# A change to a kernel

A Trainium2 kernel in Tile. Each change is traced through the code before it is run; then its result is given, and at the end why.

## The inputs

From the reference program:

~~~python
D_MODEL = 1024
BATCH = 1
SEQ = 512
DEPTH = 1
CHUNK = 64
D_MIX = D_MODEL
GROUP_W = D_MIX // 4
EPS = 1e-6
SB_HEADS = 4
SB_HEAD_DIM = GROUP_W // SB_HEADS
SB_BLOCK = 128
RG_WIDTH = GROUP_W
RG_BLOCKS = 4
RG_BLOCK_DIM = RG_WIDTH // RG_BLOCKS
RG_CONV = 4
RG_C = 8.0
HG_HEADS = 4
HG_DK = GROUP_W // HG_HEADS
HG_DV = GROUP_W // HG_HEADS
M2_HEADS = 4
M2_HEAD_DIM = GROUP_W // M2_HEADS
M2_GROUPS = 2
M2_STATE = 128
M2_CONV = 4
M2_CONV_DIM = GROUP_W + 2 * M2_GROUPS * M2_STATE
N_EXPERTS = 32
TOP_K = 4
D_FF = D_MODEL
SWIGLU_LIMIT = 7.0
SWIGLU_ALPHA = 1.702
MOE_BLOCK = 128
IN_WIDTHS = ([GROUP_W] * 3
             + [GROUP_W] * 2
             + [GROUP_W] * 4
             + [GROUP_W, M2_CONV_DIM, M2_HEADS])
D_IN = sum(IN_WIDTHS)
kernel_name = "hybrid_sb_rglru_hgrn2_ssd_moe"
_first_inputs = setup_inputs
_narrow_inputs = setup_inputs
~~~

The reference program's inputs, by name, type and shape:

~~~text
x: float32 [1, 512, 1024]
norm_mix_g: float32 [1, 1024]
w_in: float32 [1, 1024, 3332]
sb_norm_g: float32 [1, 256]
rg_conv_w: float32 [1, 4, 256]
rg_conv_b: float32 [1, 256]
rg_wa: float32 [1, 4, 64, 64]
rg_ba: float32 [1, 256]
rg_wx: float32 [1, 4, 64, 64]
rg_bx: float32 [1, 256]
rg_lambda: float32 [1, 256]
rg_norm_g: float32 [1, 256]
hg_lower_bounds: float32 [1, 256]
hg_norm_g: float32 [1, 256]
m2_conv_w: float32 [1, 4, 768]
m2_conv_b: float32 [1, 768]
m2_dt_bias: float32 [1, 4]
m2_a_log: float32 [1, 4]
m2_d: float32 [1, 4]
m2_norm_g: float32 [1, 256]
w_out: float32 [1, 1024, 1024]
norm_ffn_g: float32 [1, 1024]
router_w: float32 [1, 1024, 32]
router_b: float32 [1, 32]
moe_w_gu: float32 [1, 32, 1024, 2048]
moe_b_gu: float32 [1, 32, 2048]
moe_w_down: float32 [1, 32, 1024, 1024]
moe_b_down: float32 [1, 32, 1024]
final_norm_g: float32 [1024]
~~~

## The kernel

This version passes the check below. Parts that the changes do not touch are left out, as marked.

~~~python
import concourse.bass as bass
import concourse.tile as tile
from concourse import mybir
from concourse.bass import ds
from concourse.masks import make_identity
from concourse._compat import with_exitstack
from contextlib import ExitStack
from itertools import islice
import concourse._compat as _compat
def _quiet(msg, *args, **kwargs):
    pass
_compat.warn_once_per_call_stack = _quiet
# ... lines 13 to 17 left out
FR = mybir.dt.float32r
BF = mybir.dt.bfloat16
# ... lines 20 to 22 left out
OP = mybir.AluOpType
PSUM = bass.MemoryType.PSUM
T, D, KD, NT = 512, 1024, 8, 4
EPS = 1e-6
T4 = 17
PAR = [("sb_norm_g", 2), ("rg_conv_w", 8), ("rg_conv_b", 2), ("rg_ba", 2), ("rg_bx", 2),
       ("rg_lambda", 2), ("rg_norm_g", 2), ("hg_lower_bounds", 2), ("hg_norm_g", 2), ("m2_conv_w", 24),
       ("m2_conv_b", 6), ("m2_norm_g", 2), ("norm_ffn_g", 8)]
NE, NHV = 32, 14
LIMIT, ALPHA = 7.0, 1.702
# ... lines 33 to 39 stand in the diff
    nc.vector.tensor_copy(c["identb"], ident[0:64, 0:64])
    it = ra.tile([128, 192], I32, name="it_i")
    nc.gpsimd.iota(it, pattern=[[1, 192]], base=0, channel_multiplier=0)
    iota = c["iota"] = keep.tile([128, 192], F32, name="iota")
    nc.gpsimd.tensor_copy(iota, it)
    pi = keep.tile([128, 1], I32, name="pi_i")
    nc.gpsimd.iota(pi, pattern=[[0, 1]], base=0, channel_multiplier=1)
    pc = c["pc"] = keep.tile([128, 8], F32, name="pc")
# ... lines 48 to 50 left out
    p32 = keep.tile([128, 1], I32, name="p32")
# ... lines 52 to 63 left out
    of = c["onef"] = keep.tile([128, 128], F32, name="onef")
    nc.gpsimd.memset(of, 1.0)
    tris = ra.tile([128, 128], F32, name="tris")
    nc.gpsimd.affine_select(tris, of, pattern=[[1, 128]], compare_op=OP.is_gt, fill=0.0, base=0, channel_multiplier=-1)
    c["trib"] = keep.tile([128, 128], BF, name="trib")
    nc.gpsimd.tensor_copy(c["trib"], tris)
    c["tri3"] = keep.tile([32, 3, 32], F32, name="tri3")
    nc.gpsimd.tensor_copy(c["tri3"], tris[0:32, None, 0:32].to_broadcast([32, 3, 32]))
    c["rb"] = keep.tile([128, NE], F32, name="rb")
    nc.sync.dma_start(c["rb"], a["router_b"].to_broadcast([128, NE]))
    c["gB"] = ra.tile([128, D], F32, name="gB")
    nc.sync.dma_start(c["gB"], a["norm_ffn_g"].to_broadcast([128, D]))
# ... lines 76 to 94 stand in the diff
        g.tensor_copy(bgu[:, cols], b)
        g.tensor_tensor(b, b, bgu[:, cols], op=OP.subtract)
        g.tensor_copy(bgu[32:64, cols], b[32:64, :])
# ... lines 98 to 106 stand in the diff
    if q < 8:
        nc.sync.dma_start(w, a["moe_w_gu"][0, esl, 128 * q:128 * q + 128, :].rearrange("e p f -> p (e f)"))
    else:
        q -= 8
        src = a["moe_w_down"][0, esl, 256 * q:256 * q + 256, :].rearrange("e (p j) f -> p (e j) f", j=2)
        nc.sync.dma_start(w.rearrange("p (j f) -> p j f", j=2), src)
    return w
def moe_prefetch(nc, ring, a):
    return [moe_chunk(nc, ring, a, None, q) for q in range(RING)]
class Router:
    def __init__(r, tc, a, acc, mp, tb, ra, c, hg, s2p):
        r.s2p = s2p
        r.hg = hg
        r.tc, r.nc, r.a, r.acc, r.mp, r.tb, r.ra, r.c = tc, tc.nc, a, acc, mp, tb, ra, c
# ... lines 121 to 130 left out
        rt = tb
# ... lines 132 to 145 left out
    def bank(r):
        return r.mp.tile([128, 512], F32, name="m")
    def rstd_a(r, o, i_, scale):
        r.nc.scalar.activation(o, i_, AF.Ln, bias=r.eps, scale=scale)
        r.nc.scalar.activation(o, o, AF.Exp, scale=-0.5)
    def rstd_b(r, o, i_, scale, tmp):
        nc = r.nc
        nc.vector.tensor_scalar(i_, i_, scale, EPS, op0=OP.mult, op1=OP.add)
# ... lines 154 to 157 left out
    def tile(r, i):
        nc, c = r.nc, r.c
        h = r.acc[:, i, :]
        hT = r.ra.tile([128, KD, 128], F32, name="hT")
        hg = r.hg[:, 1024 * (i % 2):1024 * (i % 2) + 1024]
# ... lines 163 to 168 left out
                nc.tensor.transpose(p[:, 128 * k:128 * k + 128], h[:, 512 * b + 128 * k:512 * b + 128 * k + 128], c["ident"])
# ... lines 170 to 175 left out
        nc.scalar.activation(xh, h, AF.Square, accum_out=r.ssq[:, i:i + 1])
# ... lines 177 to 197 left out
        nc.scalar.activation(xh, hg, AF.Copy, scale=ri)
# ... lines 199 to 209 left out
    def tables(r):
        nc, c, rt = r.nc, r.c, r.tb
# ... lines 212 to 218 left out
        pt = r.bank()
        for i in range(NT):
            nc.tensor.transpose(pt[0:32, 128 * i:128 * i + 128], r.pm[:, i, :], c["ident"])
        sc = r.sc = rt.tile([96, 8], F32, name="sc")
# ... lines 223 to 228 left out
        PM = r.PM = rt.tile([96, NTB], F32, name="PM")
# ... lines 230 to 241 left out
    def more(r):
        nc, c, rt = r.nc, r.c, r.tb
        pc, iota, pk, PM, sc = c["pc"], c["iota"], r.pk, r.PM, r.sc
        cnt, kc, rank, cap, ov, nb, st, t0 = (sc[:, i:i + 1] for i in range(8))
# ... lines 246 to 258 left out
        nc.vector.tensor_scalar(t0, rank, 1.0, 32.0, op0=OP.is_equal, op1=OP.mult)
        nc.vector.scalar_tensor_tensor(cap, cap, 64.0, t0, op0=OP.add, op1=OP.add)
# ... lines 261 to 304 left out
        nc.vector.tensor_tensor(r.posP[:, :, 32:64], p[:, 0:128].rearrange("p (i r) -> p i r", r=32),
                                ob[:, None, :].to_broadcast([128, NT, 32]), op=OP.subtract)
        yield
    def bdown(r):
        nc = r.nc
        for i in range(NT):
            ps_ = [r.bank(), r.bank()]
            for dh in range(2):
                nc.tensor.matmul(ps_[dh], r.gmT[:, 128 * i:128 * i + 128], r.c["bd"][:, 512 * dh:512 * dh + 512],
                                 start=True, stop=True)
            for dh in range(2):
                o = r.acc[:, i, 512 * dh:512 * dh + 512]
# ... lines 317 to 323 stand in the diff
    def bank():
        return mp.tile([128, 512], F32, name="m")
    sp = ctx.enter_context(tc.tile_pool(name="sp", bufs=3))
    wk = rt.wk = ctx.enter_context(tc.tile_pool(name="wk", bufs=1))
    class Unit:
        def __init__(u, col, heavy, base=0):
            u.heavy, u.base, u.n, u.col = heavy, base, 128 if heavy else 32 if base else 64, col
            if col is not None:
                u.pos = posP[:, :, col:col + 1]
                u.gate = gatP[:, :, col:col + 1]
                u.sel = PMb[:, col:col + 1]
# ... lines 335 to 381 left out
    def bias(us):
# ... lines 383 to 389 left out
                    nc.tensor.matmul(u.h[q], bl, c["bgu"][:, 512 * q:512 * q + 512], start=True, stop=False)
# ... lines 391 to 400 left out
                    nc.tensor.matmul(u.h[q], bl, c["bgu"][:, 512 * q:512 * q + 512], start=True, stop=False)
    def gemm1(us, chunk, pre, k):
        W = chunk(k)
# ... lines 404 to 414 left out
    def act_a(u, x):
        if x == 0:
            u.av = wk.tile([128, 1024], F32, name="av")
# ... lines 418 to 439 left out
        for t_ in range(4):
# ... lines 441 to 453 left out
    def gemm2(us, chunk, pre, f):
        W = down_tile(chunk, f)
        for u in us:
# ... lines 457 to 461 left out
            elif u.base:
                if f == 1:
                    act_t(u, 0, None)
                if f % 2:
                    for j in range(2):
                        W = down_tile(chunk, f - 1 + j)
                        for dh in range(2):
                            o = 64 * j + 32 * dh
                            nc.tensor.matmul(u.y[0][o:o + 32, :], u.aT[:, j, f // 2, :], W[:, 512 * dh:512 * dh + 512],
                                             start=f == 1, stop=f == KD - 1)
            else:
                for dh in range(2):
                    nc.tensor.matmul(u.y[0][64 * dh:64 * dh + 64, :], u.aT[:, 2 * (f // 4) + f % 2, (f // 2) % 2, :],
# ... lines 475 to 481 stand in the diff
                dh, j = x % 2, x // 2 * 64
                parts.append((dh, slice(j + n * dh, j + n * dh + n), slice(j + n - n * dh, j + 2 * n - n * dh)))
            for dh, s_, o_ in parts:
                nc.scalar.activation(u.yS[s_, dh, :], u.y[0][s_, :], AF.Copy)
            for dh, s_, o_ in parts:
                nc.vector.tensor_tensor(u.yS[o_, dh, :], u.y[0][s_, :], u.yS[s_, dh, :].bitcast(F32), op=OP.subtract)
            return
        n = len(u.y)
        u.yH = wk.tile([128, n, 512], FR, name="yH")
        u.yL = wk.tile([128, n, 512], FR, name="yL")
# ... lines 492 to 494 left out
    def combine(u):
        p = bank()
        nc.tensor.matmul(p, u.idc.to_broadcast([NTB, 128]), posT, start=True, stop=True)
        S = s2p.tile([128, T], FR, tag="s2", name="S")
        sc = pc[:, 0:1] if u.heavy else pc[:, 2:3] if u.base else pc[:, 1:2]
        nc.vector.tensor_scalar(S, p, sc, None, op0=OP.is_equal)
# ... lines 501 to 522 left out
        for _ in range(n):
# ... lines 524 to 583 left out
    def loader(n):
        got = dict(enumerate(first)) if n == 0 else {}
        reg = None
        if n:
            col = seq[n][0].col
# ... lines 589 to 642 left out
    def final(after=None):
# ... lines 644 to 648 left out
        for j in range(0, NT, 2):
# ... lines 650 to 652 left out
                o = wk.tile([128, D], F32, tag="av", name="fsq")
                nc.scalar.activation(o, acc[:, i, :], AF.Square, accum_out=fs[:, i:i + 1])
            v, ri, t_ = (fs[:, 4 * x + j:4 * x + j + 2] for x in range(3))
            rt.rstd_a(ri, v, 1.0 / D)
            ws.append((j, v, ri, t_))
        for j, v, ri, t_ in ws:
# ... lines 659 to 694 left out
def tile_kernel(ctx, tc, a, out):
    nc = tc.nc
    idp = ctx.enter_context(tc.tile_pool(name="idp", bufs=1))
    mp = ctx.enter_context(tc.tile_pool(name="mp", bufs=4, space=PSUM))
# ... lines 699 to 701 left out
    const = br_es.enter_context(tc.tile_pool(name="const", bufs=1))
    ps_es = mix_es.enter_context(ExitStack())
    ps = ps_es.enter_context(tc.tile_pool(name="ps", bufs=4, space=PSUM))
    proj_es = mix_es.enter_context(ExitStack())
    pre = ExitStack()
    prep = pre.enter_context(tc.tile_pool(name="prep", bufs=1))
    uw = proj_es.enter_context(tc.tile_pool(name="uw", bufs=1, side="right"))
    wst = proj_es.enter_context(tc.tile_pool(name="wst", bufs=3, side="right"))
    ctx.enter_context(tc.manual_schedule())
    def pbank():
        return ps.tile([128, 512], F32, name="p")
    def mbank():
        return mp.tile([128, 512], F32, name="m")
# ... lines 715 to 723 stand in the diff
            c0 = blocks[len(loaded)]
            w = wst.tile([128, KD, 260], F32, name="wnat")
            nc.sync.dma_start(w[:, :, 0:256], a["w_in"][0, :, c0:c0 + 256].rearrange("(k p) c -> p k c", p=128))
            if c0 == 512:
                nc.sync.dma_start(w[:, :, 256:260], a["w_in"][0, :, 3328:3332].rearrange("(k p) c -> p k c", p=128))
            loaded.append(w)
    for _ in range(3):
        load_block()
    prow = const.tile([128, 128], F32, name="prow")
    pcol = {}
    npar = 0
    for name, n in PAR:
        src = a[name]
        if len(src.shape) == 3:
            src = src.rearrange("o k (r p) -> (o k r) p", p=128)
        else:
            src = src.rearrange("o (r p) -> (o r) p", p=128)
        nc.sync.dma_start(prow[npar:npar + n, :], src)
        pcol[name] = npar
# ... lines 743 to 746 left out
    dcol = const.tile([128, 2], F32, name="dcol")
    for ti in range(2):
        for hh in range(2):
            h = 2 * ti + hh
            nc.sync.dma_start(dcol[64 * hh:64 * hh + 64, ti:ti + 1], a["m2_d"][0:1, h:h + 1].to_broadcast([64, 1]))
    wab = const.tile([128, 4, 128], F32, name="wab")
    ident = idp.tile([128, 128], F32, name="ident")
# ... lines 754 to 756 left out
    tiny_t = const.tile([128, 1], F32, name="tiny_t")
    nc.gpsimd.memset(tiny_t, 2.0 ** -62)
    nc.gpsimd.memset(wab, 0.0)
    for ti in range(2):
        for hh in range(2):
# ... lines 762 to 774 left out
    for i in range(NT):
# ... lines 776 to 779 left out
        nc.scalar.activation(ri, ri, AF.Exp, scale=-0.5)
        xs.append(prep.tile([128, D], F32, name="xs", bufs=4))
# ... lines 782 to 844 left out
    def fill(n=1):
        for _ in range(n):
            next(filler, None)
    raw = {}
    def to_raw(name, sl, scale=None):
        def f(s):
            if name not in raw:
                raw[name] = t4(name)
            if scale is None:
                nc.scalar.activation(raw[name][:, sl, :], s.p, AF.Copy)
            else:
                nc.scalar.activation(raw[name][:, sl, :], s.p, AF.Copy, scale=scale)
        return f
# ... lines 858 to 868 left out
    def v_dt(s):
        if "va" not in raw:
            raw["va"] = t4("va")
        nc.scalar.activation(raw["va"].rearrange("p i (b c) -> p (i b) c", b=2)[:, s.tok, :], s.p[:, 0:256], AF.Copy)
        nc.vector.tensor_tensor(dtr[:, s.tok, :], s.p[:, 256:260], dtb[:, 0, :], op=OP.add)
    def v_i(s):
        if "vi" not in raw:
            raw["vi"] = t4("vi")
        nc.scalar.activation(raw["vi"].rearrange("p i (b c) -> p (i b) c", b=2)[:, s.tok, :], s.p[:, 0:256], AF.Copy)
    def add(block, *evacs):
        for j, e in enumerate(evacs):
            items.append(Item(block, j, e, j if len(evacs) == 4 else None))
# ... lines 881 to 888 stand in the diff
    add(8, to_raw("bg", 0), to_raw("bg", 1))
    add(9, to_raw("zg", 0), to_raw("zg", 1))
    for x in range(3):
        add(10 + x, *(conv_to(f"xc{x}", j, j, "m2_conv_w", 6, "m2_conv_b", 2 * x + j) for j in range(2)))
    for k in range(KD):
        if k == 1:
            pk.append(pbank())
# ... lines 896 to 898 left out
        nc.scalar.activation(uH[:, k, :], pk[k], AF.Copy, scale=g)
# ... lines 900 to 904 left out
    blk64 = const.tile([128, 128], F32, name="blk64")
# ... lines 906 to 911 left out
    restart = const.tile([128, T], F32, name="restart")
# ... lines 913 to 922 left out
        for lv in (0, 1, 2, 3, 4):
# ... lines 924 to 930 left out
    mixp = br_es.enter_context(tc.tile_pool(name="mixp", bufs=1))
    def t4(name):
        return mixp.tile([128, 2, T], F32, tag="t4", bufs=T4, name=name)
    def t2(name):
        return mixp.tile([128, T], F32, tag="t2", bufs=4, name=name)
# ... lines 936 to 942 left out
    par = const.tile([128, npar], F32, name="par")
    nc.vector.tensor_copy(par, pps[:, :npar])
    gcol = idp.tile([128, KD], F32, name="gcol")
    nc.vector.tensor_copy(gcol, par[:, pcol["norm_ffn_g"]:pcol["norm_ffn_g"] + KD])
    def col(name, j):
        return par[:, pcol[name] + j:pcol[name] + j + 1]
# ... lines 949 to 954 left out
    def a_z(u):
        i, hp, W = u["i"], u["hp"], u["W"]
        u["p"] = []
        for hh in range(2):
# ... lines 959 to 965 left out
        for hh in range(2):
# ... lines 967 to 969 left out
    def a_keep(u):
        W = u["W"]
# ... lines 972 to 976 left out
        nc.scalar.activation(ee, ee, AF.Ln, bias=1.0)
        nc.vector.tensor_scalar(u["cc"][:, :, :W], zz, 0.0, None, op0=OP.max)
    def a_scan(u):
        for hh in range(2):
# ... lines 981 to 992 left out
        for hh in range(2):
# ... lines 994 to 1002 left out
    def side(g, n=1):
        for _ in range(n):
            if next(g, "end") == "end":
                return
    mH = mixtp.tile([128, KD, T], FR, name="mH")
    mL = mixtp.tile([128, KD, T], FR, name="mL")
    def norm_out(os, mats, cnt, gname, k0, gates=None, bank=mbank):
        sqs = []
        for o in os:
            sqs.append(t2("sq"))
            nc.scalar.activation(sqs[-1], o, AF.Square)
        yield
        for j, o in enumerate(os):
            if not (mats == "all" and j):
                p = bank()
                if mats == "all":
                    for q, sq in enumerate(sqs):
                        nc.tensor.matmul(p, ones, sq, start=q == 0, stop=q == len(sqs) - 1)
                else:
                    nc.tensor.matmul(p, mats, sqs[j], start=True, stop=True)
                yield
                rr = t2("rr")
                nc.scalar.activation(rr, p, AF.Ln, bias=eps_t, scale=1.0 / cnt)
                nc.scalar.activation(rr, rr, AF.Exp, scale=-0.5)
            m = t2("mm")
            nc.vector.scalar_tensor_tensor(m, o, col(gname, j), rr, op0=OP.mult, op1=OP.mult)
            if gates is not None:
                nc.vector.tensor_tensor(m, m, gates[j], op=OP.mult)
# ... lines 1031 to 1036 stand in the diff
        u = A[n]
        if n < 7:
            a_z(A[n + 1])
        a_keep(u)
        fill(2)
        a_scan(u)
        if n < 7:
            a_evac(A[n + 1])
        a_exp(u)
# ... lines 1046 to 1056 stand in the diff
            for hh in range(2):
# ... lines 1058 to 1075 stand in the diff
        lx = par[:, c:c + 2]
        nc.vector.scalar_tensor_tensor(lam[:, 0, :], lx, -1.0, lx, op0=OP.mult, op1=OP.min)
        nc.scalar.activation(lam[:, 0, :], lam[:, 0, :], AF.Exp)
        w, dw, z0 = (mixp.tile([128, 2], F32, name=f"lw{i}") for i in range(3))
        l = lam[:, 1, :]
        nc.vector.tensor_scalar(w, lam[:, 0, :], 1.0, None, op0=OP.add)
        nc.scalar.activation(l, w, AF.Ln)
# ... lines 1083 to 1087 left out
        nc.vector.reciprocal(dw, dw)
        nc.vector.tensor_tensor(l, l, dw, op=OP.mult)
        nc.vector.tensor_tensor(l, l, lam[:, 0, :], op=OP.mult)
        nc.vector.tensor_scalar(w, lx, 0.0, -1.0, op0=OP.min, op1=OP.mult)
        nc.vector.tensor_tensor(l, l, w, op=OP.add)
        nc.vector.tensor_scalar(lam[:, 2, :], l, 8.0, None, op0=OP.mult)
# ... lines 1094 to 1165 stand in the diff
        nc.gpsimd.memset(tt_, 0.0)
    def c_dec(lv):
        ex = t2("ex").rearrange("p (i b) -> p i b", i=2)
        ey = t2("ey").rearrange("p (i b) -> p i b", i=2)
        if lv == 0:
            ev = lambda t_: t_.rearrange("p i (b two) -> p i b two", two=2)
            nc.scalar.activation(ex, ev(cf)[:, :, :, 1], AF.Exp)
            nc.scalar.activation(ey, ev(cf)[:, :, :, 1], AF.Exp, scale=-1.0)
        else:
            m = 1 << lv
            bl = lambda t_: t_.rearrange("p i (b j) -> p (i b) j", j=2 * m)
            dd = t4("dd")
            G_ = bl(cG)
            nc.vector.tensor_tensor(bl(dd), G_, G_[:, :, m - 1:m].to_broadcast([128, T // m, 2 * m]), op=OP.subtract)
            nc.scalar.activation(ex.rearrange("p i (b j) -> p (i b) j", j=m), bl(dd)[:, :, m:], AF.Exp)
            nc.scalar.activation(ey.rearrange("p i (b j) -> p (i b) j", j=m), bl(dd)[:, :, :m], AF.Exp, scale=-1.0)
        return ex, ey
    def c_qk(lv, ex, ey):
        if lv == 0:
            ev = lambda t_: t_.rearrange("p i (b two) -> p i b two", two=2)
            nc.gpsimd.tensor_copy(ev(Q)[:, :, :, 0], ev(cq)[:, :, :, 0])
            nc.gpsimd.tensor_copy(ev(K)[:, :, :, 0], ev(ck)[:, :, :, 0])
            nc.vector.tensor_tensor(ev(Q)[:, :, :, 1], ev(cq)[:, :, :, 1], ex, op=OP.mult)
            nc.vector.tensor_tensor(ev(K)[:, :, :, 1], ev(ck)[:, :, :, 1], ey, op=OP.mult)
        else:
            m = 1 << lv
            bl = lambda t_: t_.rearrange("p i (b j) -> p (i b) j", j=2 * m)
            nc.vector.tensor_tensor(bl(Q)[:, :, m:], bl(cq)[:, :, m:], ex.rearrange("p i (b j) -> p (i b) j", j=m), op=OP.mult)
            nc.vector.tensor_tensor(bl(K)[:, :, :m], bl(ck)[:, :, :m], ey.rearrange("p i (b j) -> p (i b) j", j=m), op=OP.mult)
    def c_mm(lv):
        out_ = []
        for cp in range(2):
            for hh in range(2):
                p = pbank()
                pv = p.rearrange("p (x t) -> p x t", t=128)
                b = 64 * hh
                for c2 in range(2):
                    for ti in range(2):
                        t0 = 128 * (2 * cp + c2)
                        nc.tensor.matmul(pv[:, 2 * c2 + ti, :], K[b:b + 64, ti, t0:t0 + 128], Q[b:b + 64, ti, t0:t0 + 128],
                                         start=True, stop=True)
                out_.append((sc[hh][:, cp], pv))
        return out_
    def c_post(lv, out_):
        for dst, pv in out_:
            if lv == 0:
                nc.vector.tensor_tensor(dst, pv, lvm[0][:, None, :].to_broadcast([128, 4, 128]), op=OP.mult)
            elif lv <= 4:
                nc.vector.copy_predicated(dst, lvm[lv][:, None, :].to_broadcast([128, 4, 128]), pv)
            elif lv == 5:
                nc.scalar.activation(dst[0:32, :, 32:64], pv[0:32, :, 32:64], AF.Copy)
                nc.scalar.activation(dst[64:96, :, 96:128], pv[64:96, :, 96:128], AF.Copy)
            else:
                nc.scalar.activation(dst[0:64, :, 64:128], pv[0:64, :, 64:128], AF.Copy)
# ... lines 1220 to 1222 left out
    def d_small():
# ... lines 1224 to 1226 left out
        nA = dtb[:, 2, :]
# ... lines 1228 to 1249 left out
        nc.vector.tensor_tensor(rem, tot, cs, op=OP.subtract)
        nc.vector.tensor_tensor(rem2[:, 0:12], rem[:, 0:12], tot[:, 4:16], op=OP.add)
        nc.vector.tensor_tensor(rem3[:, 0:8], rem2[:, 0:8], tot[:, 8:16], op=OP.add)
        yield
        p = mbank()
        nc.tensor.transpose(p[:16, 0:128], cs, ident)
# ... lines 1256 to 1297 stand in the diff
                             start=True, stop=True)
        yield
        for j in range(NT):
            nc.vector.tensor_scalar(LO(h, j, 0, 128), pr[:, 128 * j:128 * j + 128], cs[:, 4 * j + h:4 * j + h + 1], 0.0,
                                    op0=OP.subtract, op1=OP.min)
        for j in range(NT):
            for i in range(j + 1, NT):
                bias = (rem, rem2, rem3)[i - j - 1]
                nc.scalar.activation(LO(h, j, 128 * (i - j), 128), pr[:, 128 * i:128 * i + 128], AF.Exp,
                                     bias=bias[:, 4 * j + h:4 * j + h + 1])
        for j in range(NT):
            nc.scalar.activation(LO(h, j, 0, 128), LO(h, j, 0, 128), AF.Exp)
            nc.gpsimd.affine_select(LO(h, j, 0, 128), LO(h, j, 0, 128), pattern=[[1, 128]], compare_op=OP.is_ge,
                                    fill=0.0, base=0, channel_multiplier=-1)
        yield
# ... lines 1313 to 1375 stand in the diff
        w = won[n][:, 512 * c2:512 * c2 + 512]
        nc.scalar.activation(woH, w, AF.Copy)
        nc.vector.tensor_tensor(woL, w, woH.bitcast(F32), op=OP.subtract)
        return woH, woL
    def wo_mm(p, i, k, c2, woH, woL):
        for q, (mm, ww) in enumerate(((mH, woH), (mH, woL), (mL, woH))):
            nc.tensor.matmul(p, mm[:, k, 128 * i:128 * i + 128], ww, start=(k == 0 and q == 0), stop=(k == KD - 1 and q == 2))
    def wo_steps(ps_, i0):
        todo = [(k, c2) for k in range(KD) for c2 in range(2)]
        ws = [wo_half(*todo[0])]
        for n, (k, c2) in enumerate(todo):
            if n + 1 < len(todo):
                ws.append(wo_half(*todo[n + 1]))
            for i in range(2):
                wo_mm(ps_[i][c2], i0 + i, k, c2, *ws[n])
# ... lines 1391 to 1446 stand in the diff
    accp = ctx.enter_context(tc.tile_pool(name="accp", bufs=1, side="right"))
    tb = ctx.enter_context(tc.tile_pool(name="tb", bufs=1, side="right"))
    ra = mix_es.enter_context(tc.tile_pool(name="ra", bufs=1, side="right"))
    acc = accp.tile([128, NT, D], F32, name="acc")
# ... lines 1451 to 1460 stand in the diff
            nc.vector.tensor_tensor(o, o, p[c2], op=OP.add)
    hh_ = [hp.tile([128, 1024], F32, name="h") for _ in range(2)]
    pb = [[h_[:, 0:512], h_[:, 512:1024]] for h_ in hh_]
    th1 = wo_steps(pb, 2)
# ... lines 1465 to 1471 stand in the diff
        if n < 5:
            side(t0)
# ... lines 1474 to 1479 stand in the diff
    residual(pb[1], 3)
    side(t2_)
    side(t3_)
    for _ in range(3):
        side(t2_)
        side(t3_)
    side(t3_, 2)
    rt.tables()
# ... lines 1488 to 1494 stand in the diff
        "moe_b_down", "final_norm_g"]
def kernel(**inputs):
    import numpy as _np
    import concourse.bacc as _bacc
    from concourse.bass_utils import run_bass_kernel_spmd as _run
# ... lines 1500 to 1510 left out
~~~

## The check

Each version is built for the chip and then run in the instruction-level simulator with its race detector on. The run must end, and the outputs must be finite and agree with the reference within bounds. A version can fail by a data race, a semaphore race, a deadlock, NaN or inf, wrong values, a read of memory that it has not written, or a refusal by the build. The simulator fills memory that was never written with NaN and refuses most reads of bytes that still belong to an earlier tile. Tile gives a tile its slot at its first write; tiles of one tag take their slots in the order in which the code first writes them, while other ready work may be reordered; a deadlock over slots is found when the kernel is built.

## Change 1, to the kernel above

~~~diff
--- before.py
+++ after.py
@@ -33,7 +33,7 @@
 RING = 8
 NTB = 64
 BIG, LL = 7, (1, 15)
-def moe_consts(tc, a, keep, ra, ident, gcol):
+def moe_consts(tc, a, keep, ra, ident, gcol, bgu, bd):
     nc = tc.nc
     c = {"ident": ident}
     c["identb"] = keep.tile([64, 64], BF, name="identb")
@@ -76,19 +76,20 @@
     c["rw"] = ra.tile([128, KD, NE], F32, name="rw")
     nc.sync.dma_start(c["rw"], a["router_w"][0].rearrange("(k p) e -> p k e", p=128))
     nc.gpsimd.tensor_tensor(c["rw"], c["rw"], gcol[:, :, None].to_broadcast([128, KD, NE]), op=OP.mult)
-    c["bgu"] = keep.tile([96, 2048], BF, name="bgu")
-    c["bd"] = keep.tile([96, D], FR, tag="yS", name="bd")
+    c["bgu"], c["bd"] = bgu, bd
     return c
-def moe_biases(tc, a, ra, c, hg):
+def moe_biases(tc, a, bp, st):
     nc = tc.nc
-    bgu, bd = c["bgu"], c["bd"]
-    bst = [hg[0:96, 0:1024], hg[0:96, 1024:2048], ra.tile([128, D], F32, tag="hT", name="bst")[0:96, :]]
-    for f in range(3):
+    g = nc.gpsimd
+    bgu = bp.tile([96, 2048], BF, name="bgu")
+    bd = bp.tile([96, D], FR, tag="yS", name="bd")
+    bst = [st[0:96, 0:1024], st[0:96, 1024:2048]]
+    def load(f):
+        src = a["moe_b_down"][0] if f == 2 else a["moe_b_gu"][0, :, 1024 * f:1024 * f + 1024]
         for s in range(3):
-            src = a["moe_b_down"][0] if f == 2 else a["moe_b_gu"][0, :, 1024 * f:1024 * f + 1024]
-            nc.sync.dma_start(bst[f][32 * s:32 * s + 32, :], src)
-    yield
-    g = nc.gpsimd
+            g.dma_start(bst[f % 2][32 * s:32 * s + 32, :], src)
+    load(0)
+    load(1)
     for f in range(2):
         cols = slice(1024 * f, 1024 * f + 1024)
         b = bst[f]
@@ -98,9 +99,11 @@
         g.tensor_copy(bgu[64:96, cols], b[64:96, :])
         g.tensor_tensor(b[64:96, :], b[64:96, :], bgu[64:96, cols], op=OP.subtract)
         g.tensor_copy(bgu[64:96, cols], b[64:96, :])
-        yield
-    g.tensor_copy(bd, bst[2])
-    g.tensor_tensor(bd[64:96, :], bst[2][64:96, :], bd[64:96, :].bitcast(F32), op=OP.subtract)
+        if f == 0:
+            load(2)
+    g.tensor_copy(bd, bst[0])
+    g.tensor_tensor(bd[64:96, :], bst[0][64:96, :], bd[64:96, :].bitcast(F32), op=OP.subtract)
+    return bgu, bd
 def moe_chunk(nc, ring, a, reg, q):
     w = ring.tile([128, 2048], F32, name="wch")
     esl = slice(0, 1) if reg is None else ds(reg, 1)
@@ -317,7 +320,7 @@
                 nc.vector.tensor_tensor(o, o, ps_[dh], op=OP.add)
             yield
 @with_exitstack
-def moe(ctx, tc, a, out, acc, c, ring, first, rt, mp, hp, s2p):
+def moe(ctx, tc, a, out, acc, c, ring, first, rt, mp, hp, s2p, bp):
     nc = tc.nc
     ident, iota, pc = c["ident"], c["iota"], c["pc"]
     xnH, xnL, posP, gatP, posT, PMb = rt.xnH, rt.xnL, rt.posP, rt.gatP, rt.posT, rt.PMb
@@ -475,7 +478,7 @@
                                      W[:, 512 * dh:512 * dh + 512], start=f == 0, stop=f == KD - 1)
     def yout(u):
         if not u.heavy:
-            u.yS = wk.tile([128, 2, 512], FR, name="yS", tag="av") if u.base else rt.tb.tile([128, 2, 512], FR, name="yS")
+            u.yS = wk.tile([128, 2, 512], FR, name="yS", tag="av") if u.base else bp.tile([128, 2, 512], FR, name="yS")
             n = u.n
             parts = []
             for x in range(64 // n * 2):
@@ -715,9 +718,9 @@
     xin = prep.tile([128, NT, D], F32, name="xin")
     for i in range(NT):
         nc.sync.dma_start(xin[:, i, :], a["x"][0, 128 * i:128 * (i + 1), :])
-    prow0 = const.tile([KD, 128], F32, name="prow0")
+    prow0 = prep.tile([KD, 128], F32, name="prow0")
     nc.sync.dma_start(prow0, a["norm_mix_g"].rearrange("o (r p) -> (o r) p", p=128))
-    blocks = [0, 256, 512, 1280, 1536, 1792, 2048, 768, 1024, 2304, 2560, 2816, 3072]
+    blocks = [0, 256, 512, 1536, 1280, 1792, 2048, 768, 1024, 2304, 2560, 2816, 3072]
     loaded = []
     def load_block():
         if len(loaded) < len(blocks):
@@ -881,8 +884,8 @@
     add(0, to_raw("qT", 0, 0.125), to_raw("qT", 1, 0.125))
     add(1, to_raw("kT", 0), to_raw("kT", 1))
     add(2, v_dt, v_dt, v_dt, v_dt)
-    add(3, to_raw("cq", 0), to_raw("cq", 1))
-    add(4, to_raw("cf", 0), to_raw("cf", 1))
+    add(3, to_raw("cf", 0), to_raw("cf", 1))
+    add(4, to_raw("cq", 0), to_raw("cq", 1))
     add(5, v_i, v_i, v_i, v_i)
     add(6, to_raw("cg", 0), to_raw("cg", 1))
     add(7, *(conv_to("bx", j, j, "rg_conv_w", 2, "rg_conv_b", j) for j in range(2)))
@@ -1031,6 +1034,15 @@
             nc.scalar.activation(mH[:, k0 + j, :], m, AF.Copy)
             nc.vector.tensor_tensor(mL[:, k0 + j, :], m, mH[:, k0 + j, :].bitcast(F32), op=OP.subtract)
             yield
+    lb = const.tile([128, 2, 2], F32, name="lb")
+    c0 = pcol["hg_lower_bounds"]
+    lbx = par[:, c0:c0 + 2]
+    nc.vector.tensor_tensor(lb[:, 0, :], lbx, lbx, op=OP.subtract)
+    nc.scalar.activation(lb[:, 0, :], lb[:, 0, :], AF.Exp)
+    nc.vector.reciprocal(lb[:, 1, :], lb[:, 0, :])
+    nc.vector.tensor_tensor(lb[:, 0, :], lb[:, 0, :], lb[:, 1, :], op=OP.mult)
+    nc.vector.tensor_tensor(lb[:, 0, :], lb[:, 0, :], lb[:, 0, :], op=OP.subtract)
+    nc.vector.tensor_scalar(lb[:, 1, :], lb[:, 0, :], -1.0, 1.0, op0=OP.mult, op1=OP.add)
     a_z(A[0])
     a_evac(A[0])
     for n in range(8):
@@ -1046,11 +1058,23 @@
         fill(1)
         if n:
             a_tr(A[n - 1])
+    cf, cq = raw["cf"], raw["cq"]
+    nc.scalar.activation(cf, cf, AF.Sigmoid)
+    sg = t4("sg")
+    nc.scalar.activation(sg, cq, AF.Sigmoid)
     fill(1)
     a_tr(A[7])
+    for j in range(2):
+        nc.vector.tensor_scalar(cf[:, j, :], cf[:, j, :], lb[:, 1, j:j + 1], lb[:, 0, j:j + 1], op0=OP.mult, op1=OP.add)
+    ck, cG = t4("ck"), t4("cG")
+    nc.gpsimd.tensor_scalar(ck, cf, -1.0, 1.0, op0=OP.mult, op1=OP.add)
+    nc.vector.tensor_tensor(cq, cq, sg, op=OP.mult)
+    fill(1)
+    for j in range(2):
+        nc.scalar.activation(cf[:, j, :], cf[:, j, :], AF.Ln, bias=tiny_t)
+        nc.vector.tensor_tensor_scan(cG[:, j, :], restart, cf[:, j, :], 0.0, op0=OP.mult, op1=OP.add)
     va = raw["va"].rearrange("p i (b c) -> p (i b) c", b=2)
-    fill(1)
-    oA = []
+    oA = t4("oA")
     for hp in range(2):
         p = pbank()
         for j in range(NT):
@@ -1058,18 +1082,8 @@
                 h = 2 * hp + hh
                 nc.tensor.matmul(p[64 * hh:64 * hh + 64, 128 * j:], va[:, j, 64 * h:64 * h + 64],
                                  ablk(h, j, 0, T - 128 * j), start=j == 0, stop=j == NT - 1)
-        oA.append(p)
-    nA = norm_out(oA, "all", 256, "sb_norm_g", 0)
-    side(nA)
-    lb = const.tile([128, 2, 2], F32, name="lb")
-    c0 = pcol["hg_lower_bounds"]
-    lbx = par[:, c0:c0 + 2]
-    nc.vector.tensor_tensor(lb[:, 0, :], lbx, lbx, op=OP.subtract)
-    nc.scalar.activation(lb[:, 0, :], lb[:, 0, :], AF.Exp)
-    nc.vector.reciprocal(lb[:, 1, :], lb[:, 0, :])
-    nc.vector.tensor_tensor(lb[:, 0, :], lb[:, 0, :], lb[:, 1, :], op=OP.mult)
-    nc.vector.tensor_tensor(lb[:, 0, :], lb[:, 0, :], lb[:, 0, :], op=OP.subtract)
-    nc.vector.tensor_scalar(lb[:, 1, :], lb[:, 0, :], -1.0, 1.0, op0=OP.mult, op1=OP.add)
+        nc.scalar.activation(oA[:, hp, :], p, AF.Copy)
+    nA = norm_out([oA[:, 0, :], oA[:, 1, :]], "all", 256, "sb_norm_g", 0)
     def rg_const():
         lam = raw["lam"] = mixp.tile([128, 3, 2], F32, name="lam")
         c = pcol["rg_lambda"]
@@ -1094,72 +1108,44 @@
         nc.vector.tensor_scalar(lam[:, 1, :], lam[:, 2, :], -1.0, None, op0=OP.mult)
         yield
     rc = rg_const()
-    side(rc)
-    fill(1)
-    side(nA)
-    bx, bg = raw["bx"], raw["bg"]
-    t1 = t4("t1")
-    nc.scalar.activation(t1, bg, AF.Square)
-    nc.vector.tensor_scalar(t1, t1, 0.044715, 1.0, op0=OP.mult, op1=OP.add)
-    nc.vector.tensor_tensor(t1, t1, bg, op=OP.mult)
-    side(rc)
-    fill(1)
-    side(nA, 2)
-    lam = raw["lam"]
-    cq, cf, cg = raw["cq"], raw["cf"], raw["cg"]
+    cg = raw["cg"]
     vi = raw["vi"].rearrange("p i (b c) -> p (i b) c", b=2)
-    nc.scalar.activation(cf, cf, AF.Sigmoid)
-    brr, big, bth = t4("brr"), t4("big"), t4("bth")
-    pr = []
-    for j in range(2):
-        for x in range(2):
-            pr.append(pbank())
-            nc.tensor.matmul(pr[-1], wab[:, 2 * x + j, :], bx[:, j, :], start=True, stop=True)
-    fill(1)
-    for j in range(2):
-        nc.vector.tensor_scalar(cf[:, j, :], cf[:, j, :], lb[:, 1, j:j + 1], lb[:, 0, j:j + 1], op0=OP.mult, op1=OP.add)
-    ck, cG = t4("ck"), t4("cG")
-    nc.gpsimd.tensor_scalar(ck, cf, -1.0, 1.0, op0=OP.mult, op1=OP.add)
-    sg = t4("sg")
-    nc.scalar.activation(sg, cq, AF.Sigmoid)
-    nc.vector.tensor_tensor(cq, cq, sg, op=OP.mult)
-    for j in range(2):
-        nc.scalar.activation(brr[:, j, :], pr[2 * j], AF.Sigmoid, bias=col("rg_ba", j))
-        nc.scalar.activation(big[:, j, :], pr[2 * j + 1], AF.Sigmoid, bias=col("rg_bx", j))
-    fill(1)
-    for j in range(2):
-        nc.scalar.activation(bth[:, j, :], brr[:, j, :], AF.Tanh, scale=lam[:, 2, j:j + 1])
-    sg = t4("sg")
-    nc.scalar.activation(sg, cg, AF.Sigmoid)
-    nc.scalar.activation(t1, t1, AF.Sigmoid, scale=1.5957691216057308)
-    nc.gpsimd.tensor_tensor(cg, cg, sg, op=OP.mult)
-    nc.vector.tensor_tensor(big, big, bx, op=OP.mult)
-    nc.vector.tensor_tensor(bg, bg, t1, op=OP.mult)
-    fill(1)
-    def b_rest():
+    def b_all():
+        bx, bg, lam = raw["bx"], raw["bg"], raw["lam"]
+        t1 = t4("t1")
+        nc.scalar.activation(t1, bg, AF.Square)
+        nc.vector.tensor_scalar(t1, t1, 0.044715, 1.0, op0=OP.mult, op1=OP.add)
+        nc.vector.tensor_tensor(t1, t1, bg, op=OP.mult)
+        yield
+        brr, big, bth = t4("brr"), t4("big"), t4("bth")
+        for j in range(2):
+            for x, (o, bn) in enumerate(((brr, "rg_ba"), (big, "rg_bx"))):
+                p = mbank()
+                nc.tensor.matmul(p, wab[:, 2 * x + j, :], bx[:, j, :], start=True, stop=True)
+                nc.scalar.activation(o[:, j, :], p, AF.Sigmoid, bias=col(bn, j))
+        yield
+        for j in range(2):
+            nc.scalar.activation(bth[:, j, :], brr[:, j, :], AF.Tanh, scale=lam[:, 2, j:j + 1])
+        nc.scalar.activation(t1, t1, AF.Sigmoid, scale=1.5957691216057308)
+        nc.vector.tensor_tensor(big, big, bx, op=OP.mult)
+        nc.vector.tensor_tensor(bg, bg, t1, op=OP.mult)
+        yield
         for j in range(2):
             nc.scalar.activation(brr[:, j, :], brr[:, j, :], AF.Exp, scale=lam[:, 1, j:j + 1])
         mu = t4("mu")
         nc.vector.tensor_tensor(mu, brr, brr, op=OP.mult)
-        yield
         nc.vector.scalar_tensor_tensor(bth, mu, 1.0, bth, op0=OP.add, op1=OP.mult)
+        yield
         nc.scalar.activation(bth, bth, AF.Sqrt)
         yield
         nc.vector.memset(bth[:, :, 0:1], 1.0)
         nc.vector.tensor_tensor(big, big, bth, op=OP.mult)
-        yield
         for j in range(2):
             nc.vector.tensor_tensor_scan(bth[:, j, :], brr[:, j, :], big[:, j, :], 0.0, op0=OP.mult, op1=OP.add)
         yield
         nc.vector.tensor_tensor(bth, bth, bg, op=OP.mult)
-        yield from norm_out([bth[:, 0, :], bth[:, 1, :]], "all", 256, "rg_norm_g", 2)
-    sB = b_rest()
-    for j in range(2):
-        nc.scalar.activation(cf[:, j, :], cf[:, j, :], AF.Ln, bias=tiny_t)
-        nc.vector.tensor_tensor_scan(cG[:, j, :], restart, cf[:, j, :], 0.0, op0=OP.mult, op1=OP.add)
-    side(sB)
-    fill(1)
-    side(sB)
+        raw["hs"] = bth
+        yield
     sc = [t4(f"sc{hh}").rearrange("p a (x t) -> p a x t", t=128) for hh in range(2)]
     Q, K = t4("qb"), t4("kb")
     for tt_ in (Q, K):
@@ -1256,42 +1242,9 @@
         yield
         nc.vector.tensor_copy(csT, p[:16, 0:128])
         yield
-    sD = d_small()
-    exy = c_dec(0)
-    c_qk(0, *exy)
-    exy = c_dec(1)
-    fill(1)
-    eG = qh = None
-    gl = mixp.tile([128, 2, NT], F32, name="gl")
-    b4 = lambda t_: t_.rearrange("p i (c j) -> p (i c) j", j=128)
-    for lv in range(7):
-        o_ = c_mm(lv)
-        if lv < 6:
-            c_qk(lv + 1, *exy)
-        fill(1)
-        c_post(lv, o_)
-        if lv < 5:
-            exy = c_dec(lv + 2)
-        side(sB)
-        side(sD)
-        if lv == 4:
-            eG = t4("eG")
-            nc.scalar.activation(eG, cG, AF.Exp)
-            dl_ = t4("dd")
-            nc.vector.tensor_tensor(b4(dl_), b4(cG)[:, :, 127:128].to_broadcast([128, 8, 128]), b4(cG), op=OP.subtract)
-            nc.scalar.activation(dl_, dl_, AF.Exp)
-        if lv == 5:
-            nc.vector.tensor_copy(gl, eG.rearrange("p i (c j) -> p i c j", j=128)[:, :, :, 127])
-            nc.vector.tensor_tensor(dl_, dl_, ck, op=OP.mult)
-            nc.vector.tensor_tensor(eG, eG, cq, op=OP.mult)
-            qh = eG
-        fill(1 if lv % 2 else 0)
-    st = mixp.tile([128, 2, 64], F32, name="st")
     LT = []
     LO = lambda h, j, lo, n: LT[4][:, 256 * h + lo:256 * h + lo + n] if j == 2 else LT[h][:, AO[j] + lo:AO[j] + lo + n]
     def d_decay(h):
-        if not LT:
-            LT.extend(t4(f"LT{x}").rearrange("p a b -> p (a b)") for x in range(5))
         pr = mbank()
         for i in range(NT):
             nc.tensor.matmul(pr[:, 128 * i:128 * i + 128], ident[0:16, 4 * i + h:4 * i + h + 1].to_broadcast([16, 128]), csT,
@@ -1313,63 +1266,57 @@
     def decays():
         for h in range(4):
             yield from d_decay(h)
-    side(sB, 100)
-    side(sD, 100)
     sL = decays()
-    oC = [pbank(), pbank()]
-    for c in range(NT):
-        t0 = 128 * c
-        if c < NT - 1:
-            pt = pbank()
-            for ti in range(2):
-                nc.tensor.transpose(pt[:, 128 * ti:128 * ti + 128], dl_[:, ti, t0:t0 + 128], ident)
-            kn = t2("kn")[:, 0:256]
-            nc.scalar.activation(kn, pt[:, 0:256], AF.Copy)
-        for ti in range(2):
-            for hh in range(2):
-                h = 2 * ti + hh
-                o = oC[ti][64 * hh:64 * hh + 64, t0:t0 + 128]
-                nc.tensor.matmul(o, vi[:, c, 64 * h:64 * h + 64], sc[hh][:, c // 2, 2 * (c % 2) + ti, :],
-                                 start=True, stop=c == 0)
-            if c:
-                for hh in range(2):
-                    b = 64 * hh
-                    o = oC[ti][b:b + 64, t0:t0 + 128]
-                    nc.tensor.matmul(o, st[b:b + 64, ti, :], qh[b:b + 64, ti, t0:t0 + 128], start=False, stop=True)
-        side(sL)
+    sD = d_small()
+    exy = c_dec(0)
+    c_qk(0, *exy)
+    exy = c_dec(1)
+    side(nA)
+    fill(1)
+    gl = mixp.tile([128, 2, NT], F32, name="gl")
+    b4 = lambda t_: t_.rearrange("p i (c j) -> p (i c) j", j=128)
+    for lv in range(7):
+        o_ = c_mm(lv)
+        if lv < 6:
+            c_qk(lv + 1, *exy)
+        fill(2)
+        c_post(lv, o_)
+        if lv < 5:
+            exy = c_dec(lv + 2)
+        side(nA)
+        side(sD)
+        side(rc)
+        if lv == 3:
+            fill(100)
+            proj_es.close()
+            ring = ctx.enter_context(tc.tile_pool(name="ring", bufs=RING, side="right"))
+            s2p = ctx.enter_context(tc.tile_pool(name="s2p", bufs=6, side="right"))
+            won = []
+            for k in range(0, KD, 2):
+                w = ring.tile([128, 2048], F32, name="wch")
+                nc.sync.dma_start(w.rearrange("p (j f) -> p j f", j=2),
+                                  a["w_out"][0, 128 * k:128 * k + 256, :].rearrange("(j p) f -> p j f", p=128))
+                won += [w[:, 0:1024], w[:, 1024:2048]]
+            for _ in range(3):
+                w = ring.tile([128, 2048], F32, name="wch")
+                LT.extend((w[:, 0:1024], w[:, 1024:2048]))
+            hg = ring.tile([128, 2048], F32, name="wch")
+            bp = ctx.enter_context(tc.tile_pool(name="bp", bufs=1, side="right"))
+            bgu, bd = moe_biases(tc, a, bp, hg)
+        if lv == 4:
+            eG = t4("eG")
+            nc.scalar.activation(eG, cG, AF.Exp)
+            dl_ = t4("dd")
+            nc.vector.tensor_tensor(b4(dl_), b4(cG)[:, :, 127:128].to_broadcast([128, 8, 128]), b4(cG), op=OP.subtract)
+            nc.scalar.activation(dl_, dl_, AF.Exp)
+            side(sL, 4)
+        if lv == 5:
+            nc.vector.tensor_copy(gl, eG.rearrange("p i (c j) -> p i c j", j=128)[:, :, :, 127])
+            nc.vector.tensor_tensor(dl_, dl_, ck, op=OP.mult)
+            nc.vector.tensor_tensor(eG, eG, cq, op=OP.mult)
+            qh = eG
+            side(sL, 4)
         fill(1)
-        if c < NT - 1:
-            pu = pbank()
-            for ti in range(2):
-                for hh in range(2):
-                    h = 2 * ti + hh
-                    nc.tensor.matmul(pu[64 * hh:64 * hh + 64, 64 * ti:64 * ti + 64], kn[:, 64 * h:64 * h + 64],
-                                     vi[:, c, 64 * h:64 * h + 64], start=True, stop=True)
-            for ti in range(2):
-                if c == 0:
-                    nc.vector.tensor_copy(st[:, ti, :], pu[:, 64 * ti:64 * ti + 64])
-                else:
-                    nc.vector.scalar_tensor_tensor(st[:, ti, :], st[:, ti, :], gl[:, ti, c:c + 1],
-                                                   pu[:, 64 * ti:64 * ti + 64], op0=OP.mult, op1=OP.add)
-        side(sL)
-    nC = norm_out(oC, blk64, 64, "hg_norm_g", 4, gates=[cg[:, 0, :], cg[:, 1, :]])
-    side(nC)
-    fill(1)
-    side(nC)
-    fill(100)
-    side(nC, 100)
-    side(sL, 100)
-    proj_es.close()
-    ring = ctx.enter_context(tc.tile_pool(name="ring", bufs=RING, side="right"))
-    s2p = ctx.enter_context(tc.tile_pool(name="s2p", bufs=6, side="right"))
-    first, won = [], []
-    for k in range(0, KD, 2):
-        w = ring.tile([128, 2048], F32, name="wch")
-        nc.sync.dma_start(w.rearrange("p (j f) -> p j f", j=2),
-                          a["w_out"][0, 128 * k:128 * k + 256, :].rearrange("(j p) f -> p j f", p=128))
-        won += [w[:, 0:1024], w[:, 1024:2048]]
-    while len(first) < RING - 4:
-        first.append(moe_chunk(nc, ring, a, None, len(first)))
     def wo_half(n, c2):
         woH = s2p.tile([128, 512], FR, tag="s2", name="woH")
         woL = s2p.tile([128, 512], FR, tag="s2", name="woL")
@@ -1391,56 +1338,108 @@
             yield
     zg, xcs = raw["zg"], [raw[f"xc{x}"] for x in range(3)]
     xc = [xcs[i // 2][:, i % 2, :] for i in range(6)]
+    sB = b_all()
     for x in (1, 2, 0):
         sg = t4("sg")
         nc.scalar.activation(sg, xcs[x], AF.Sigmoid)
         nc.vector.tensor_tensor(xcs[x], xcs[x], sg, op=OP.mult)
-    sg = t4("sg")
-    nc.scalar.activation(sg, zg, AF.Sigmoid)
-    nc.gpsimd.tensor_tensor(zg, zg, sg, op=OP.mult)
-    pa = [[mbank() for _ in range(2)] for _ in range(2)]
-    th0 = wo_steps(pa, 0)
+    for g_ in (zg, cg):
+        sg = t4("sg")
+        nc.scalar.activation(sg, g_, AF.Sigmoid)
+        nc.gpsimd.tensor_tensor(g_, g_, sg, op=OP.mult)
+    side(sB)
+    st = mixp.tile([128, 2, 64], F32, name="st")
     xd = t4("xd").rearrange("p a (b h c) -> p (a b) h c", b=2, c=64)
     oD = []
     def d_score(g, j):
         n = T - 128 * j
-        p = pbank()
+        p = mbank()
         nc.tensor.matmul(p[:, :n], xc[2 + g][:, 128 * j:128 * j + 128], xc[4 + g][:, 128 * j:], start=True, stop=True)
         return p
-    pscore = d_score(0, 0)
-    for i2 in range(2):
-        p = pbank()
-        for i in range(2):
+    def d_loop():
+        pscore = d_score(0, 0)
+        for i2 in range(2):
+            p = mbank()
+            for i in range(2):
+                for ti in range(2):
+                    nc.tensor.transpose(p[:, 256 * i + 128 * ti:256 * i + 128 * ti + 128],
+                                        xc[ti][:, 128 * (2 * i2 + i):128 * (2 * i2 + i) + 128], ident)
+            nc.vector.tensor_tensor(xd[:, 2 * i2:2 * i2 + 2].rearrange("p i h c -> p (i h) c"),
+                                    p.rearrange("p (x c) -> p x c", c=64),
+                                    dt[:, 8 * i2:8 * i2 + 8][:, :, None].to_broadcast([128, 8, 64]), op=OP.mult)
+        gj = [(g, j) for g in range(2) for j in range(NT)]
+        for x, (g, j) in enumerate(gj):
+            n = T - 128 * j
+            if j == 0:
+                po = mbank()
+            for hh in range(2):
+                l_ = LO(2 * g + hh, j, 0, n)
+                nc.vector.tensor_tensor(l_, l_, pscore[:, :n], op=OP.mult)
+            if x + 1 < len(gj):
+                pscore = d_score(*gj[x + 1])
+            yield
+            for hh in range(2):
+                h = 2 * g + hh
+                nc.tensor.matmul(po[64 * hh:64 * hh + 64, 128 * j:], xd[:, j, h, :], LO(h, j, 0, n), start=j == 0, stop=j == NT - 1)
+            if j == NT - 1:
+                y = t2("y")
+                nc.vector.scalar_tensor_tensor(y, xc[g], dcol[:, g:g + 1], po, op0=OP.mult, op1=OP.add)
+                nc.vector.tensor_tensor(y, y, zg[:, g, :], op=OP.mult)
+                oD.append(y)
+        yield
+    dD = d_loop()
+    oC = [pbank(), pbank()]
+    for c in range(NT):
+        t0 = 128 * c
+        if c < NT - 1:
+            pt = pbank()
             for ti in range(2):
-                nc.tensor.transpose(p[:, 256 * i + 128 * ti:256 * i + 128 * ti + 128],
-                                    xc[ti][:, 128 * (2 * i2 + i):128 * (2 * i2 + i) + 128], ident)
-        nc.vector.tensor_tensor(xd[:, 2 * i2:2 * i2 + 2].rearrange("p i h c -> p (i h) c"),
-                                p.rearrange("p (x c) -> p x c", c=64),
-                                dt[:, 8 * i2:8 * i2 + 8][:, :, None].to_broadcast([128, 8, 64]), op=OP.mult)
-    gj = [(g, j) for g in range(2) for j in range(NT)]
-    for x, (g, j) in enumerate(gj):
-        n = T - 128 * j
-        if j == 0:
-            po = pbank()
-        for hh in range(2):
-            l_ = LO(2 * g + hh, j, 0, n)
-            nc.vector.tensor_tensor(l_, l_, pscore[:, :n], op=OP.mult)
-        if x + 1 < len(gj):
-            pscore = d_score(*gj[x + 1])
-        side(th0)
-        for hh in range(2):
-            h = 2 * g + hh
-            nc.tensor.matmul(po[64 * hh:64 * hh + 64, 128 * j:], xd[:, j, h, :], LO(h, j, 0, n), start=j == 0, stop=j == NT - 1)
-        if j == NT - 1:
-            y = t2("y")
-            nc.vector.scalar_tensor_tensor(y, xc[g], dcol[:, g:g + 1], po, op0=OP.mult, op1=OP.add)
-            nc.vector.tensor_tensor(y, y, zg[:, g, :], op=OP.mult)
-            oD.append(y)
+                nc.tensor.transpose(pt[:, 128 * ti:128 * ti + 128], dl_[:, ti, t0:t0 + 128], ident)
+            kn = t2("kn")[:, 0:256]
+            nc.scalar.activation(kn, pt[:, 0:256], AF.Copy)
+        for ti in range(2):
+            for hh in range(2):
+                h = 2 * ti + hh
+                o = oC[ti][64 * hh:64 * hh + 64, t0:t0 + 128]
+                nc.tensor.matmul(o, vi[:, c, 64 * h:64 * h + 64], sc[hh][:, c // 2, 2 * (c % 2) + ti, :],
+                                 start=True, stop=c == 0)
+            if c:
+                for hh in range(2):
+                    b = 64 * hh
+                    o = oC[ti][b:b + 64, t0:t0 + 128]
+                    nc.tensor.matmul(o, st[b:b + 64, ti, :], qh[b:b + 64, ti, t0:t0 + 128], start=False, stop=True)
+        side(sB)
+        side(dD)
+        if c < NT - 1:
+            pu = pbank()
+            for ti in range(2):
+                for hh in range(2):
+                    h = 2 * ti + hh
+                    nc.tensor.matmul(pu[64 * hh:64 * hh + 64, 64 * ti:64 * ti + 64], kn[:, 64 * h:64 * h + 64],
+                                     vi[:, c, 64 * h:64 * h + 64], start=True, stop=True)
+            for ti in range(2):
+                if c == 0:
+                    nc.vector.tensor_copy(st[:, ti, :], pu[:, 64 * ti:64 * ti + 64])
+                else:
+                    nc.vector.scalar_tensor_tensor(st[:, ti, :], st[:, ti, :], gl[:, ti, c:c + 1],
+                                                   pu[:, 64 * ti:64 * ti + 64], op0=OP.mult, op1=OP.add)
+        side(dD)
+    side(sB)
+    side(dD, 100)
+    side(sB, 100)
+    hs = raw["hs"]
+    pa = [[mbank() for _ in range(2)] for _ in range(2)]
+    th0 = wo_steps(pa, 0)
+    nB = norm_out([hs[:, 0, :], hs[:, 1, :]], "all", 256, "rg_norm_g", 2, bank=pbank)
+    nC = norm_out(oC, blk64, 64, "hg_norm_g", 4, gates=[cg[:, 0, :], cg[:, 1, :]], bank=pbank)
     nD = norm_out(oD, ones, 128, "m2_norm_g", 6, bank=pbank)
-    for _ in range(4):
-        side(nD)
-        side(th0)
-    side(nD, 100)
+    first = []
+    for _ in range(3):
+        first.append(moe_chunk(nc, ring, a, None, len(first)))
+    for g in (nB, nC, nD):
+        for _ in range(5):
+            side(g)
+            side(th0)
     ps_es.close()
     br_es.close()
     hp = ctx.enter_context(tc.tile_pool(name="hp", bufs=2, space=PSUM))
@@ -1451,10 +1450,8 @@
     for i in range(NT):
         nc.sync.dma_start(acc[:, i, :], a["x"][0, 128 * i:128 * (i + 1), :])
     side(th0, 100)
-    hg = ra.tile([128, 2048], F32, name="hg")
-    mc = moe_consts(tc, a, tb, ra, ident, gcol)
+    mc = moe_consts(tc, a, tb, ra, ident, gcol, bgu, bd)
     rt = Router(tc, a, acc, mp, tb, ra, mc, hg, s2p)
-    bs = moe_biases(tc, a, ra, mc, hg)
     def residual(p, i):
         for c2 in range(2):
             o = acc[:, i, 512 * c2:512 * c2 + 512]
@@ -1465,7 +1462,6 @@
     side(th1, 2)
     residual(pa[0], 0)
     residual(pa[1], 1)
-    side(bs, 100)
     t0, t1 = rt.tile(0), rt.tile(1)
     for n in range(6):
         side(th1, 2)
@@ -1474,6 +1470,8 @@
         if n > 0:
             side(t1)
     side(th1, 100)
+    while len(first) < RING - 1:
+        first.append(moe_chunk(nc, ring, a, None, len(first)))
     t2_, t3_ = rt.tile(2), rt.tile(3)
     residual(pb[0], 2)
     side(t2_)
@@ -1488,7 +1486,7 @@
     while len(first) < RING:
         first.append(moe_chunk(nc, ring, a, None, len(first)))
     mix_es.close()
-    moe(tc, a, out, acc, mc, ring, first, rt, mp, hp, s2p)
+    moe(tc, a, out, acc, mc, ring, first, rt, mp, hp, s2p, bp)
 _INS = ["x", "norm_mix_g", "w_in", "sb_norm_g", "rg_conv_w", "rg_conv_b", "rg_wa", "rg_ba", "rg_wx", "rg_bx",
         "rg_lambda", "rg_norm_g", "hg_lower_bounds", "hg_norm_g", "m2_conv_w", "m2_conv_b", "m2_dt_bias", "m2_a_log",
         "m2_d", "m2_norm_g", "w_out", "norm_ffn_g", "router_w", "router_b", "moe_w_gu", "moe_b_gu", "moe_w_down",
~~~

### Trace

1. The diff, hunk by hunk.
- `moe_consts` takes `bgu` and `bd` as arguments.
- `moe_biases` becomes a plain function. It stages in two halves of `st` with DMAs on gpsimd, and puts both outputs in pool `bp`.
- `moe` takes `bp`; the light `yS` comes from it.
- `prow0` moves from `const` to `prep`.
- Blocks 1280 and 1536 swap, and so do the `cq` and `cf` items.
- `lb` moves before the A loop. The `cf`/`cq`/`ck`/`cG` work moves right after it, and `oA` becomes an SBUF t4 tile.
- `b_rest` becomes `b_all`, later and with `mbank`.
- At `lv == 3` the projection pools close and `ring`, `s2p` and `bp` open. `LT` and `hg` are ring tiles.
- The C recurrence runs beside `d_loop`. `nB`, `nC`, `nD` interleave with `th0`.
- `first` grows by 3, then 4, then 1.

2. Block swap. `blocks[3]` is 1536, the second of the four widths starting at 1280, and `add(3, ...)` now stores `cf`. `blocks[4]` is 1280 with `cq`. The `c0 == 512` extra load keeps index 2. The names match the columns.

3. Are `cf`, `cq` and `va` whole after the A loop? The loop makes 8 × 3 = 24 fills. After q and k, 4+2+2 = 8 items suffice. The old code needed 18 items, through `bg`, within 26 fills, so 24 leave ample room even though the filler's body is left out.

4. Bias staging. `load(0)` and `load(1)` write rows 0:96 of both halves. The f=0 group reads and writes `b`; `load(2)` overwrites half 0 afterwards in program order, which is a tracked WAR. `bd` copies `bst[0]`, which holds `moe_b_down` by then. All operands are SBUF, legal for gpsimd, and no DMA casts. Rows 96:128 are never read here. `bd` and the light `yS` share tag `yS`, both 4096 bytes per partition.

5. Ring slots, 8. First writes: four `won`, then `hg` (by the bias DMA at lv 3), then three `LT` tiles at lv 4 and 5: 8 tiles. Three chunks are then written after `side(dD, 100)`. Could they wait for `won`, which `th1` still reads, and block the `acc` loads behind them on sync? That would be a cycle through `residual`. Slots come from a free pool, and the three `LT` tiles have their last reads in `d_loop`, traced earlier. The three chunks take those. The next four come after `side(th1, 100)`, when `won` is done; the last comes after `rt.tables()`, once the router has finished with `hg`. No cycle.

6. `LT` contents. `d_decay` has two yields, four heads make 8, and `side(sL, 4)` runs twice: 8 steps, so every `LO` block is written before `d_loop`. `LT[4]` holds 256 columns per head, 1024 in all.

7. Does `d_decay(0)` at lv 4 find `csT` written? `side(sD)` has run 5 times by then. The visible tail has a yield after `rem3`, one after the transpose, then the copy. The copy falls in step h+3, with h the yields in the omitted part of `d_small`; it holds for h ≤ 2. Those lines are left out, so this stays a risk. Seven sides remain in place of the old `side(sD, 100)`.

8. t4 slots, 17. At lv 3: `cq ck cG Q K sc0 sc1` 7, plus `vi cg bx bg zg xc0 xc1 xc2` 8, plus one `dd`: 16. `oA` is last read in the fourth `nA` step, at lv 2; until then, even with every projection out, the count is 17. At lv 4: 15 + `eG` + `dl_` = 17, with `c_dec(6)`'s `dd` already read. Later `sc0 sc1 eG dl_ vi cg bx bg zg xc0-2` are 12; with `t1 brr big xd bth` 17, after which `t1` and `bx` free and `mu` fits. Just before `oA`, the storage behind `ablk` is left out, so that moment cannot be counted.

9. t2 slots, stated 4. In `nC`, j=0: two `y`, `sq1`, `rr`, `m` make 5. Is that a deadlock? The old `nD` at j=0 held exactly `y0 y1 sq1 rr m`, also 5, and that version builds. So the printed 4 does not give the effective capacity under this counting, and `nC`'s peak equals one already accommodated. `nB` needs 4. `nA` beside `ex`, `ey` needs 4: `sq0 sq1`, then `rr m`.

10. PSUM. `d_loop` holds `po`, `pscore` and a passing `p` in `mp`, while `b_all` uses one bank within a step: at most 4. `pa` takes four after both generators finish. `ps` holds `oC[0]`, `oC[1]`, `pt`, `pu`; the norms later use the two spare banks. `hp` opens after `ps_es.close()`.

11. Does `th0` read `mH` before it is written? Taking one yield per half step (the loop's tail shows `yield`), `side(g)` precedes `side(th0)`. Step 5 reads k=2, after `nB` wrote it at its step 3. Step 9 reads k=4, after `nC` step 3 (fourth trip). Step 13 reads k=6, after `nD` step 3. Step 15 reads k=7, after `nD` step 5. Five steps finish each norm, including the two-matmul ones. `nA` gets 8 steps. Ordered.

12. `b_all`: `raw["lam"]` is made by `rc`, whose old consumer needed only two sides; now seven run. `hs` is read after `side(sB, 100)`. `st` is written at c=0 before its c=1 read. `ck` reads `cf` before the in-place Ln in program order.

13. Pool stack. The right side pops `wst` and `uw` after `fill(100)`, then pushes `ring`, `s2p`, `bp`, `accp`, `tb`, `ra`; `mix_es` pops `ra` from the top. `bp` adds 8 KiB beside `mixp`; the whole total cannot be formed from the printed lines.

14. Weighing. No printed line gives a certain fault. The open items are the step count of `d_small`, the t4 count near `oA`, and the SBUF total. The riskiest new access is `th0` reading `mH` beside the norms, closed by `side(g)` standing before `side(th0)`. The forecast is a pass; should it fail, a slot deadlock or lack of space is likeliest.

Verdict before the run: it passes the check (chance of passing: 73 in 100).

### Result

The version deadlocked.

~~~text
DeadlockException: Deadlock detected!
Tile mm_2363 (needed by I-2364, InstTensorScalarPtr from kernel.py::1031) is waiting for a slot of tag 't2' of pool 'mixp' (bufs=4); all of that tag's slots are held by rr_2360, sq_2336, y_2128, y_2174.
If the tiles on a line above must be live at the same time, raise bufs= for their tag or give some of them another tag.
  line 1505, in kernel: with tile.TileContext(nc) as tc:
~~~

## Trying a fix

The message: `mm_2363`, written by line 1031, needs a fifth `t2` slot; `rr_2360`, `sq_2336` and two `y` hold four. Counting numbers from `y_2174`, with a yield likely closing each half step of `th0`, places `sq_2336` as the second `sq` of `nD`, so the tile is `m` for `j == 0`. That `sq` is freed by the matmul of `j == 1`, in `nD` step 4. TensorE meets `th0` step 13 first (5 + 5 + 3 trips). It reads `mH` at k=6, which derives from the waiting `m`: a cycle. The old `nD` met step 11, k=5, there, so TensorE could pass; the new loop `for g in (nB, nC, nD)` shifted it. `nC` meets step 8, k=3, and passes. A repair must put `nD` step 4 before `th0` step 13; an extra leading `side(g)` does so without more SBUF.

~~~diff
--- before.py
+++ after.py
@@ -1438,4 +1438,5 @@
         first.append(moe_chunk(nc, ring, a, None, len(first)))
     for g in (nB, nC, nD):
+        side(g)
         for _ in range(5):
             side(g)
~~~

With the lead, `nD` step 3 is followed by `th0` step 12, which reads k=5, and then by the matmul that frees the second `sq`; step 13 comes afterwards. `nC` step 3 meets `th0` step 7, k=3, already written by `nB`. The norms keep their order and every `mH` write still precedes its reads. No tile or space is added. What may remain is a later slot deadlock hidden so far, mainly around the ring and the router. Chance of passing: 77 in 100.

The patched version read memory that it had not written, or went out of bounds.

~~~text
RuntimeError: Attempt to read data for sbuf tensor csT_1317 (id: 164) accessed memory that's uninitialized
~~~

### A second try, on top of the first

The first fault is gone: the build reports no deadlock, and the run now reaches a fault that the deadlock hid. The simulator refuses a read of `csT_1317` as never written. `csT` is written by `nc.vector.tensor_copy(csT, p[:16, 0:128])` near the end of `d_small`, and `d_decay` reads it as a matmul operand. In the loop over `lv`, `side(sD)` has run five times when `side(sL, 4)` starts at `lv == 4`; the left-out yields of `d_small` are evidently too many for that. The old code ran `side(sD, 100)` before making `sL`; the change deleted that line. Trace step 7 left this open as a risk. A repair must finish `sD` before the first `side(sL, 4)`. After it `rem`, `rem2`, `rem3` and the `dt` that `d_loop` uses are complete too.

~~~diff
--- before.py
+++ after.py
@@ -1310,4 +1310,5 @@
             nc.vector.tensor_tensor(b4(dl_), b4(cG)[:, :, 127:128].to_broadcast([128, 8, 128]), b4(cG), op=OP.subtract)
             nc.scalar.activation(dl_, dl_, AF.Exp)
+            side(sD, 100)
             side(sL, 4)
         if lv == 5:
~~~

With `sD` drained first, the copy into `csT` precedes every read in program order, so Tile adds the wait. The `yield` after each step means nothing else changes; the later `side(sD)` calls become empty. The remaining steps of `d_small` run one `mp` bank at a time as far as printed. New risk is slight: a slot taken in a left-out line while `eG` and `dl_` are held. Values after this point have not yet been checked, which weighs more. Chance of passing: 80 in 100.

The patched version passed the check.

The run confirms both cures for the check; the patched version was not run on a chip. Neither "must" holds strictly: freeing `t2` slots also serves, and only `d_small` through its `csT` copy must precede `side(sL, 4)`. "nothing else changes" is false: the remaining `sD` steps move from levels 5 and 6 to level 4. That `dt` is completed rests on left-out lines. No run tested the leads of `nB` and `nC` alone.

## Why change 1 failed

Two rules decide the case. A tile that waits for a slot must not be needed by an instruction that stands, on an in-order queue, ahead of the one that frees the slot. MATMULs run in program order, as the Trainium skill's TensorE page states. The order of the calls comes from the code. Before the change the old loop kept `th0` two steps further back beside `nD`, so the freeing matmul could issue.

The second rule is the check's: most reads, this one among them, need an earlier write. Tile orders accesses as the code writes them, so no wait can supply a write that comes later. The old drain of `d_small` protected `csT`.

On a chip. The build stops while the instructions are being ordered, so no program exists and nothing reaches a chip.

The trace in hindsight. Step 9 went wrong. It counted five tiles for four slots, saw the same five in the old `nD`, and concluded that "the printed 4 does not give the effective capacity". The capacity is four. What let the old version build was never asked: which instruction frees the slot, and what stands ahead of it. `nC` also reaches five, but the `th0` step beside it reads k = 3, already written, and its tiles are not the ones reported.

Step 11 held the key, "Step 13 reads k=6, after `nD` step 3", and closed it as an ordering question only. Step 3 miscounts: from the A loop on, the old code made 27 fills before it read `bx` and `bg`, 24 in the loop and three after it, not 26. That does not change its conclusion.

Step 7 named the second fault and the right bound, h ≤ 2, but left it open. The first try's run settles it: five calls did not reach the copy, so by that step's own count h is at least 3. The forecast weighed the doubt too lightly, since the deleted `side(sD, 100)` had made the count irrelevant.

Step 14's "No printed line gives a certain fault" is false: `bufs=4`, the two `y`, `norm_out`, `wo_steps`, the new loop and `tc.manual_schedule()` are all printed, and together they give the deadlock. That `side(g)` stands before `side(th0)` settles only the order of the `mH` accesses, not the slots.

To carry over. When a change re-times interleaved generators and a tag's count exceeds its `bufs`, find the instruction that must free a slot. Check whether anything ahead of it on its in-order queue, here an earlier matmul on TensorE, needs the tile that is waiting for that slot, directly or through other instructions. Where a change deletes a drain such as `side(sD, 100)`, prove that the remaining calls reach each write before its first read.
